# Adaptive-norm mixing block with product-key expert layer and final norm

A Trainium2 kernel in Tile, and a series of changes to it. Each change is traced through the code, then its result is given.

The kernel normalises and modulates 512 tokens, mixes them through projections with high and low float32r parts, and then evaluates a product-key expert layer. In the expert phase a Python loop over `CE = 124` weight chunks emits TensorE matmuls and interleaves generators: `searches_E` runs `topk_tile` per token tile, `gates_E` builds dense gates and stores them to the DRAM tiles `Gd[1]` to `Gd[3]`, and `dots` gathers expert rows. Token tile 0 and part of the work of the first `XB = 64` tokens of tile 1 go through row gathers, and the rest through dense chunks weighted by the stored gates. Counters such as `given`, `gready`, `bdone` and `sready` decide the order in which the generators emit instructions. Data dependencies and pool slots, several with one slot per tag (`g`, `ij`, `ps_t`), order what has been emitted.

## The inputs

The reference program's inputs, by name, type and shape:

~~~text
x: float32 [1, 512, 1024]
c: float32 [1, 1024]
w_ada: float32 [1, 1024, 6144]
b_ada: float32 [1, 6144]
norm1_g: float32 [1, 1024]
w_in: float32 [1, 1024, 2560]
conv_a_w: float32 [1, 3, 512]
conv_b_w: float32 [1, 4, 512]
conv_b_b: float32 [1, 512]
w_r: float32 [1, 8, 64, 64]
b_r: float32 [1, 8, 64]
w_i: float32 [1, 8, 64, 64]
b_i: float32 [1, 8, 64]
lru_lambda: float32 [1, 8, 64]
gn_a: float32 [1, 512]
gn_b: float32 [1, 512]
w_out: float32 [1, 1024, 1024]
norm2_g: float32 [1, 1024]
w_q: float32 [1, 1024, 1024]
sub_keys: float32 [1, 8, 2, 128, 64]
expert_u: float32 [1, 16384, 1024]
expert_v: float32 [1, 16384, 1024]
final_g: float32 [1024]
~~~

## The kernel

This version passes the check below. Parts that the changes do not touch are left out, as marked.

~~~python
from contextlib import ExitStack
from itertools import chain, cycle
import concourse.bass as bass
import concourse.tile as tile
from concourse import mybir
from concourse._compat import with_exitstack
F32 = mybir.dt.float32
FR = mybir.dt.float32r
F16 = mybir.dt.float16
I32 = mybir.dt.int32
U32 = mybir.dt.uint32
AF = mybir.ActivationFunctionType
OP = mybir.AluOpType
AX = mybir.AxisListType
T = 512
D = 1024
KB = 8
NT = 4
NE = 128
EPS = 1e-6
SMALL = {}
_off = 0
# ... lines 23 to 26 left out
NSMALL = _off
@with_exitstack
def block_kernel(ctx, tc, xT, small, w_ada1, w_ada, b_ada, w_in, w_r, w_i, w_out, w_q, keys, uT, u, v, final_g, out):
    nc = tc.nc
    PS = bass.MemoryType.PSUM
    const = ctx.enter_context(tc.tile_pool(name="const", bufs=1))
    persist = ctx.enter_context(tc.tile_pool(name="persist", bufs=1))
    wring = ctx.enter_context(tc.tile_pool(name="wring", bufs=2))
    dram = ctx.enter_context(tc.tile_pool(name="dram", bufs=1, space=bass.MemoryType.DRAM))
    def sm(name, lo=0, n=None):
        o, w = SMALL[name]
        return small_sb[:, o + lo:o + lo + (w if n is None else n)]
    small_sb = const.tile([128, NSMALL], F32, name="small_sb")
    nc.sync.dma_start(small_sb, small)
    boot = ExitStack()
    ii = boot.enter_context(tc.tile_pool(name="boot", bufs=1)).tile([128, 128], I32, name="ii")
    nc.gpsimd.iota(ii, pattern=[[1, 128]], base=0, channel_multiplier=-1)
    ident = const.tile([128, 128], F32, name="ident")
    nc.vector.tensor_scalar(ident, ii, 0.0, None, op0=OP.is_equal)
    boot.close()
    iota = const.tile([128, 128], F32, name="iota")
    nc.gpsimd.iota(iota, pattern=[[1, 128]], base=0, channel_multiplier=0, allow_small_or_imprecise_dtypes=True)
    const.tile([128, 24], F32, name="pad")
    ones = const.tile([128, 1], F32, name="ones")
    nc.vector.memset(ones, 1.0)
    sel2 = const.tile([128, XB], F32, name="sel2")
    nc.vector.tensor_add(sel2, ident[:, 0:XB], ident[:, XB:2 * XB])
    h2 = persist.tile([128, 2, KB, T], FR, name="h2")
    h2h, h2l = h2[:, 0], h2[:, 1]
    def load_w(src):
        raw = wring.tile([128, KB, 128], F32, name="wraw", bufs=WR)
        nc.sync.dma_start(raw, src)
        return raw
    def high(raw):
        hi = wring.tile([128, KB, 128], FR, name="whi", bufs=WB)
        nc.scalar.activation(hi, raw, AF.Copy)
        return hi
    def low(raw, hi):
        lo = wring.tile([128, KB, 128], FR, name="wlo", bufs=WB)
        nc.vector.tensor_sub(lo, raw, hi.bitcast(F32))
        return lo
    def split_w(raw):
        hi = high(raw)
        return hi, low(raw, hi)
    def mm3(ps, hi, lo, xh, xl, ks, first, last):
        for k in ks:
            nc.tensor.matmul(ps, hi[:, k, :], xh(k), start=first and k == ks[0], stop=False)
            nc.tensor.matmul(ps, hi[:, k, :], xl(k), start=False, stop=False)
            nc.tensor.matmul(ps, lo[:, k, :], xh(k), start=False, stop=last and k == ks[-1])
    pro = ExitStack()
    pers2 = pro.enter_context(tc.tile_pool(name="pers2", bufs=1))
    xs = pers2.tile([128, KB, T], F32, name="xs")
    for k in range(0, KB, 2):
        nc.sync.dma_start(xs[:, k:k + 2, :], xT[k * 128:(k + 2) * 128, :].rearrange("(k p) t -> p k t", p=128))
    keys_sb = pers2.tile([128, 8, 128], F32, name="keys_sb")
    psA = pro.enter_context(tc.tile_pool(name="psA", bufs=1, space=PS))
    psZ = pro.enter_context(tc.tile_pool(name="psZ", bufs=1, space=PS))
    sq_pool = pro.enter_context(tc.tile_pool(name="sq", bufs=2))
    adac = const.tile([128, 48], F32, name="adac")
    def rsqrt_small(dst, src, scale, n, seed=False):
        m = const.tile([128, 64], F32, name="rs_m")[:, :n]
        t = const.tile([128, 64], F32, name="rs_t")[:, :n]
# ... lines 89 to 103 left out
    ada_pool = adx.enter_context(tc.tile_pool(name="ada", bufs=2, side="right"))
    def ada_group(g):
        pr = psA.tile([128, T], F32, name="ps_row")
        nc.vector.memset(pr, 0.0)
        def piece(k, e, name="wada", bufs=3):
            wt = ada_pool.tile([128, 1024], F32, name=name, bufs=bufs)
            o = (g - 1) * 2048 + e * 1024
            nc.sync.dma_start(wt, w_ada[k * 128:(k + 1) * 128, o:o + 1024])
            return wt
        def row_mm(b, st, wt, first, last):
            nc.tensor.matmul(pr[32 * b:32 * b + 1, :], st, wt[:, (b % 2) * 512:(b % 2 + 1) * 512],
                             start=first, stop=last, skip_group_check=True)
# ... lines 116 to 131 left out
        row = ada_pool.tile([128, T], F32, name="row", bufs=2)
        nc.scalar.activation(row, pr, AF.Copy)
        pc = psA.tile([128, 4, 128], F32, name="ps_row")
# ... lines 135 to 141 left out
    cs = const.tile([128, KB], F32, name="cs")
    nc.scalar.activation(cs, sm("c"), AF.Silu)
    pst = psA.tile([128, NT], F32, name="ps_col")
    def stat(src, first, last):
        for t in range(NT):
            nc.tensor.matmul(pst[:, t:t + 1], src[:, t * 128:(t + 1) * 128], ones,
                             start=first and t == 0, stop=last and t == NT - 1, skip_group_check=True)
    sqs = []
    def sq_sum(k, split):
        if k == 0:
            sqs[:] = [pers2.tile([128, T], F32, name="sqa")]
# ... lines 153 to 155 left out
        sq = sq_pool.tile([128, T], F32, name="sq")
# ... lines 157 to 166 left out
    def rows_of(ps, rstd):
        for t in range(NT):
            nc.tensor.matmul(ps[:, t * 128:(t + 1) * 128], rstd[:, t:t + 1].to_broadcast([128, 128]), ident,
                             start=True, stop=True)
    for k in range(KB):
        sq_sum(k, False)
    rstd1 = const.tile([128, NT], F32, name="rstd1")
    rsqrt_small(rstd1, pst, 1.0 / D, NT)
    psr = psA.tile([128, T], F32, name="ps_rs")
    rows_of(psr, rstd1)
    a0 = ExitStack()
    ada0 = a0.enter_context(tc.tile_pool(name="ada0", bufs=12))
    xn1 = ada0.tile([128, KB, T], F32, name="xn1", bufs=1)
    def ada_quarter(j):
        pr = psZ.tile([128, 256], F32, name="ps_g", bufs=2)
        nc.vector.memset(pr, 0.0)
        for k2 in range(4):
            wt = ada0.tile([128, 2, 2, 256], F32, name="wada0")
# ... lines 185 to 188 left out
        row = ada0.tile([128, 256], F32, name="row0", bufs=2)
        nc.scalar.activation(row, pr, AF.Copy)
        pc = psA.tile([128, 2, 128], F32, name="ps_row")
# ... lines 192 to 201 left out
    A1 = const.tile([128, KB], F32, name="A1")
    h1h, h1l = h2h, h2l
    def modulate(t1, k, A, B, hh, hl, full=None):
        f = sq_pool.tile([128, T], F32, name="mfull")
        nc.vector.tensor_scalar(f, t1, A[:, k:k + 1], B[:, k:k + 1], op0=OP.mult, op1=OP.add)
        nc.scalar.activation(hh[:, k, :], t1, AF.Identity, scale=A[:, k:k + 1], bias=B[:, k:k + 1])
        nc.vector.tensor_sub(hl[:, k, :], f, hh[:, k, :].bitcast(F32))
        if full is not None:
            full(k, f)
# ... lines 211 to 219 left out
    sp = const.tile([128, 4], F32, name="sp")
    l4 = const.tile([128, 8, 4], F32, name="l4")
# ... lines 222 to 244 left out
    g2d = dram.tile([2, 512], F32, name="g2d")
    mx = ExitStack()
    mixp = mx.enter_context(tc.tile_pool(name="mixp", bufs=1))
    ybuf_h = mixp.tile([128, KB, T], FR, name="ybuf_h")
    ybuf_l = mixp.tile([128, KB, T], FR, name="ybuf_l")
    bdh = mixp.tile([128, KB, 128], FR, name="bdh")
    bdl = mixp.tile([128, KB, 128], FR, name="bdl")
    hmean = pers2.tile([128, 128], FR, name="sqa")
# ... lines 253 to 256 left out
    def ada_rest():
        bdr = wring.tile([128, KB, 128], F32, name="wraw", bufs=WR)
# ... lines 259 to 273 left out
    mix = mx.enter_context(tc.tile_pool(name="mix", bufs=1))
    hx = lambda k: h1h[:, k, :]
    lx = lambda k: h1l[:, k, :]
    def zblock(n, name):
# ... lines 278 to 285 left out
        ps = psZ.tile([128, T], F32, name=name, bufs=3)
# ... lines 287 to 289 left out
    def head_norm(y, c, g):
        sq = sq_pool.tile([128, T], F32, name="sq")
        nc.scalar.activation(sq, y, AF.Square)
        sqh = sq_pool.tile([128, T], FR, name="mt1")
        nc.scalar.activation(sqh, sq, AF.Copy)
        sql = sq_pool.tile([128, T], FR, name="mt1")
        nc.vector.scalar_tensor_tensor(sql, sq, EPS, sqh.bitcast(F32), op0=OP.add, op1=OP.subtract)
        ph = psA.tile([128, T], F32, name="ps_rs")
        nc.tensor.matmul(ph, hmean, sqh, start=True, stop=False)
        nc.tensor.matmul(ph, hmean, sql, start=False, stop=True)
        r0 = sq_pool.tile([128, T], F32, name="mfull")
        nc.scalar.activation(r0, ph, AF.Abs_reciprocal_sqrt)
        pr = sq_pool.tile([128, T], F32, name="sq")
# ... lines 303 to 305 left out
        yn = sq_pool.tile([128, T], F32, name="mfull")
# ... lines 307 to 309 left out
    xpad = mix.tile([128, T + 3], F32, name="xpad")
    nc.vector.memset(xpad[:, 0:3], 0.0)
    vpad = mix.tile([128, T + 2], F32, name="vpad")
    nc.vector.memset(vpad[:, 0:2], 0.0)
    pend = []
    for cb in range(4):
# ... lines 316 to 318 left out
        mt = lambda n: mix.tile([128, T], F32, name=n)
# ... lines 320 to 325 left out
        pg = psZ.tile([128, T], F32, name="ps_g", bufs=2)
        pi = psZ.tile([128, T], F32, name="ps_g", bufs=2)
        xch = mix.tile([128, T], FR, name="cg")
        nc.scalar.activation(xch, xc, AF.Copy)
        xcl = mix.tile([128, T], FR, name="acc")
# ... lines 331 to 360 left out
        y = mix.tile([128, T], F32, name="y", bufs=2)
# ... lines 362 to 364 left out
        cg = mix.tile([128, T], F32, name="cg")
# ... lines 366 to 369 left out
        acc = mix.tile([128, T], F32, name="acc")
# ... lines 371 to 374 left out
        y = mix.tile([128, T], F32, name="y", bufs=2)
# ... lines 376 to 378 left out
    pst = psA.tile([128, NT], F32, name="ps_col")
    kord = [4, 0, 5, 1, 6, 2, 7, 3]
    oraw = {0: load_w(w_out[0]), 1: load_w(w_out[1])}
    for m in range(KB):
# ... lines 383 to 385 left out
        ps = psZ.tile([128, T], F32, name="ps_z", bufs=3)
# ... lines 387 to 391 left out
    qp = pro.enter_context(tc.tile_pool(name="qp", bufs=2))
    x1d = dram.tile([T, D], F32, name="x1d")
    def x1_mm(i, bank=None):
        t, e = divmod(i, 2)
        pool, name, bufs = bank or (psZ, "ps_z", 3)
        pt = pool.tile([128, 4, 128], F32, name=name, bufs=bufs)
        for k in range(4):
            nc.tensor.transpose(pt[:, k, :], xs[:, 4 * e + k, t * 128:(t + 1) * 128], ident)
        return i, pt
    def x1_out(i, pt):
        t, e = divmod(i, 2)
        xn = qp.tile([128, T], F32, name="xn", bufs=4)
        nc.scalar.activation(xn, pt, AF.Copy)
        nc.gpsimd.dma_start(x1d[t * 128:(t + 1) * 128, e * 512:(e + 1) * 512], xn)
    rstd2 = const.tile([128, NT], F32, name="rstd2")
    rsqrt_small(rstd2, pst, 1.0 / D, NT, True)
    x1p = [x1_mm(0)]
    psr2 = psA.tile([128, T], F32, name="ps_rs")
# ... lines 410 to 414 left out
    A2 = const.tile([128, KB], F32, name="A2")
    nc.vector.scalar_tensor_tensor(A2, adac[:, 32:40], 1.0, sm("n2g"), op0=OP.add, op1=OP.mult)
    h2n = persist.tile([128, D], F32, name="h2n")
    sel = ctx.enter_context(tc.tile_pool(name="sel", bufs=1, side="right"))
    h2b = sel.tile([128, D], F32, name="h2b")
    ring = ctx.enter_context(tc.tile_pool(name="ring", bufs=1, side="right"))
    ND = T - 128
    NU = ND - XB
    h2f = [ring.tile([128, 2, NU], F32, name="act", bufs=RB // 2) for _ in range(KB // 2)]
    def full2(k, f):
        if k % 4 == 0:
            tp_cur[:] = [psZ.tile([128, 4, 128], F32, name="ps_g", bufs=2) for _ in range(2)]
        nc.tensor.transpose(tp_cur[0][:, k % 4, :], f[:, 0:128], ident)
        for e in range(2):
            nc.tensor.matmul(tp_cur[1][XB * e:XB * (e + 1), k % 4, :], f[:, 128:128 + XB], ident, start=True, stop=True)
        if k % 4 == 3:
            for dst, src in zip((h2n, h2b), tp_cur):
                nc.scalar.activation(dst[:, (k - 3) * 128:(k + 1) * 128], src, AF.Copy)
    tp_cur = []
    qraw = {0: load_w(w_q[0]), 1: load_w(w_q[1])}
    for k in range(KB):
        t1 = sq_pool.tile([128, T], F32, name="mt1")
# ... lines 437 to 441 left out
    scp = ep.enter_context(tc.tile_pool(name="scp", bufs=1, side="right"))
    top = scp.tile([128, NT, 8, 2, 16], F32, name="top")
    ti = scp.tile([128, NT, 8, 2, 16], U32, name="ti")
    scx = ExitStack()
    scs = scx.enter_context(tc.tile_pool(name="scs", bufs=1, side="right"))
    def top16(two, width, cost):
        reps = [scp.tile([128, 128], F32, name="rep", bufs=2)[:, :width] for _ in two]
# ... lines 449 to 461 left out
    def stage1(heads, tiles):
        for t in tiles:
            for h in heads:
                yield from top16([(top[:, t, h, c], ti[:, t, h, c], sc[h, c][:, t, :]) for c in range(2)], 128, 1000)
    qsp = {}
    early = chain(*(stage1([h], range(NT)) for h in range(HQ)))
    hd = lambda k: h2h[:, k, T - NU:]
    ld = lambda k: h2l[:, k, T - NU:]
    for h in range(8):
# ... lines 471 to 478 left out
        ps = psZ.tile([128, T], F32, name="ps_z", bufs=3)
        mm3(ps, hi, lo, lambda k: h2h[:, k, :], lambda k: h2l[:, k, :], range(KB), True, True)
        if h == 7:
            ps0 = psZ.tile([128, NU], F32, name="ps_z", bufs=3)
            mm3(ps0, *qsp[8], hd, ld, range(KB), True, True)
        qT = qp.tile([128, T], F32, name="qT")
        nc.scalar.activation(qT, ps, AF.Copy)
        pss = [psZ.tile([128, NT, 128], F32, name="ps_g", bufs=2) for c in range(2)]
        for t in range(NT):
            for c in range(2):
                nc.tensor.matmul(pss[c][:, t, :], qT[64 * c:64 * c + 64, t * 128:(t + 1) * 128],
# ... lines 490 to 492 left out
        for c in range(2):
            sc[h, c] = scs.tile([128, NT, 128], F32, name="sc", bufs=SCB)
# ... lines 495 to 497 left out
    act0 = ring.tile([128, 2, NU], F32, name="act", bufs=RB // 2)
# ... lines 499 to 501 left out
    NG = (T - 128) // 16
    Gd = {t: dram.tile([8, 128, 128, 16], F32, name=f"Gd{t}") for t in range(1, NT)}
    rowp = ctx.enter_context(tc.tile_pool(name="rowp", bufs=1))
    topk = ep.enter_context(tc.tile_pool(name="topk", bufs=1))
    psx = ExitStack()
    psE = psx.enter_context(tc.tile_pool(name="psE", bufs=1, space=PS, reuse_waits="tile"))
    st16 = topk.tile([128, 16], F16, name="st16")
    s16a, s16b = (scp.tile([128, 128], F32, name="rep", bufs=2)[:, 0:16] for _ in range(2))
# ... lines 510 to 515 left out
    io16 = topk.tile([128, 16], F16, name="io16")
    nc.vector.tensor_copy(io16, iota[:, :16])
    io2 = topk.tile([128, 128, 2], F16, name="io2")
    nc.vector.tensor_copy(io2, iota[:, :, None].to_broadcast([128, 128, 2]))
    zero = topk.tile([128, 8], F32, name="ssum").bitcast(I32)
    nc.gpsimd.memset(zero, 0)
    nc.gpsimd.indirect_dma_start(out=rowp.tile([128, D], F32, name="rows", bufs=GB_E)[:, :], out_offset=None, in_=u,
                                 in_offset=bass.IndirectOffsetOnAxis(ap=zero[:, 0:1], axis=0))
    idx_s = sel.tile([128, 128], I32, name="idx_s")
    g_s = sel.tile([128, 128], F32, name="g_s")
    selT = {}
    idx_b = sel.tile([128, XB], I32, name="idx_b")
    selB = sel.tile([128, XB], F32, name="selB")
    sijB = sel.tile([128, XB // 2, 2, 2], F16, name="sijB")
    ghB = sel.tile([128, XB // 2, 2], F16, name="ghB")
    peak = sel.tile([128, 32], F32, name="peak")
    def topk_tile(t):
        cand = topk.tile([128, 8, 16, 16], F16, name="oh").rearrange("p h a b -> p (h a b)").bitcast(F32)
# ... lines 534 to 539 left out
        tif = topk.tile([128, 8, 2, 16], F16, name="tif")
        nc.vector.tensor_copy(tif, ti[:, t])
        dif = topk.tile([128, 8, 16], F16, name="dif")
# ... lines 543 to 545 left out
        best = topk.tile([128, 8, 16], F32, name="best")
        pos = topk.tile([128, 8, 16], U32, name="pos")
        for h in range(0, 8, 2):
            yield from top16([(best[:, j], pos[:, j], cand[:, j, :]) for j in (h, h + 1)], 64, 700)
        g = g_s.rearrange("p (h k) -> p h k", h=8) if t == 0 else topk.tile([128, 8, 16], F32, name="g")
        nc.vector.tensor_sub(g, best, best[:, :, 0:1].to_broadcast([128, 8, 16]))
        msk = topk.tile([128, 8, 16], U32, name="msk")
# ... lines 553 to 557 left out
        pf = topk.tile([128, 8, 16], F16, name="pf")
# ... lines 559 to 561 left out
        ij = topk.tile([128, 2, 8, 16], F32, name="ij")
        for w in range(2):
            oh = topk.tile(shp, F16, name="oh")
            if w == 1:
                pf = topk.tile([128, 8, 16], F16, name="pf")
# ... lines 567 to 579 left out
            for n in (8, 4, 2):
                nc.vector.tensor_add(oh[:, :, :, 0:n], oh[:, :, :, 0:n], oh[:, :, :, n:2 * n])
            nc.vector.tensor_add(ij[:, w], oh[:, :, :, 0], oh[:, :, :, 1])
            yield 1400
        if t == 1:
            nc.vector.scalar_tensor_tensor(best, ij[:, 0], 128.0, ij[:, 1], op0=OP.mult, op1=OP.add)
            idf = best.rearrange("p h k -> p (h k)")
            for e in range(2):
                nc.vector.tensor_copy(idx_b[XB * e:XB * (e + 1), :], idf[0:XB, XB * e:XB * (e + 1)])
            sready.append(1)
            yield 900
        ssum = topk.tile([128, 8], F32, name="ssum")
        nc.vector.tensor_reduce(ssum, g, axis=AX.X, op=OP.add)
        nc.vector.reciprocal(ssum, ssum)
        nc.vector.tensor_mul(g, g, ssum[:, :, None].to_broadcast([128, 8, 16]))
        if t == 0:
            nc.vector.scalar_tensor_tensor(ij[:, 0], ij[:, 0], 128.0, ij[:, 1], op0=OP.mult, op1=OP.add)
            nc.vector.tensor_copy(idx_s, ij[:, 0].rearrange("p h k -> p (h k)"))
        else:
            yield None
            pt = psE.tile([128, 4, 128], F32, name="ps_t")
            for w in range(2):
                nc.tensor.transpose(pt[:, w, :], ij[:, w].rearrange("p h k -> p (h k)"), ident)
            nc.tensor.transpose(pt[:, 2, :], g.rearrange("p h k -> p (h k)"), ident)
            yield None
            sij = topk.tile([128, 64, 2, 2], F16, name="selT", bufs=2)
            paired = lambda ap: ap.rearrange("p (a b) -> p a b", b=2)
            for w in range(2):
                nc.scalar.activation(sij[:, :, w, :], paired(pt[:, w, :]), AF.Copy)
            gh = topk.tile([128, 64, 2], F16, name="gh", bufs=2)
            nc.scalar.activation(gh, paired(pt[:, 2, :]), AF.Copy, scale=GS)
            gl = topk.tile([128, 128], F32, name="gl", bufs=2)
            nc.vector.scalar_tensor_tensor(paired(gl), paired(pt[:, 2, :]), GS, gh, op0=OP.mult, op1=OP.subtract)
            selT[t] = (sij, gh, gl)
            if t == 1:
                for w in range(2):
                    nc.scalar.activation(sijB[:, :, w, :], paired(pt[:, w, 0:XB]), AF.Copy)
                nc.scalar.activation(selB, pt[:, 2, 0:XB], AF.Copy)
        yield 1200
        gready[t] = cur[0] + 1
    def gates_prep(sl, t0):
        oh = topk.tile([128, 8, 128], F32, name="oh8", bufs=2)
# ... lines 622 to 629 left out
        ig = topk.tile([128, 2, 4, 128, 2], F16, name="igh", bufs=2)
        lazy.append((ig[:, 0], of[:, :, 0], gh[:, a0][:, :, None, :].to_broadcast([128, 4, 128, 2])))
        lows.append((of, ig, gl, t0))
        return of, ig
    lows, lazy = [], []
    def settle():
        while lazy:
            o, a, b = lazy.pop(0)
            nc.vector.tensor_tensor(o, a, b, op=OP.mult)
    def gates_low(n):
        for _ in range(n):
            if lows:
                of, ig, gl, t0 = lows[0]
                k = next(low_k)
                nc.scalar.activation(ig[:, 1, k // 2, :, k % 2], of[:, k // 2, 0, :, k % 2], AF.Copy,
                                     scale=gl[:, t0 + k:t0 + k + 1])
                if k == 7:
                    lows.pop(0)
    low_k = cycle(range(8))
    def gates_mm(oh, ig, k0):
        pg = psE.tile([128, 4, 128], F32, name="ps_gt", bufs=4)
        for k in range(4):
            a, b = divmod(k0 + k, 2)
            for w in range(2):
                nc.tensor.matmul(pg[:, k, :], oh[:, a, 1, :, b], ig[:, w, a, :, b], start=w == 0, stop=w == 1)
        return pg
    gst = {}
    def gates_out(t, t0, pg, scale):
        gq, q4 = divmod(t0 // 4, 4)
        if q4 == 0:
            gst[t] = stgp[0].tile([128, 128, 16], F32, name="stg", bufs=2)
        if scale is None:
            nc.scalar.activation(gst[t][:, :, q4 * 4:q4 * 4 + 4], pg.rearrange("p t n -> p n t"), AF.Copy, scale=1.0 / GS)
        else:
            for k in range(4):
                nc.scalar.activation(gst[t][:, :, q4 * 4 + k], pg[:, k, :], AF.Copy, scale=scale[:, t0 + k:t0 + k + 1])
        if q4 == 3:
            stores.append((t, gq, gst[t]))
    gpre, gpost, stores = [], [], []
    def gates_store():
        while stores:
            t, gq, st = stores.pop()
            for e in (1, 0):
                eng = nc.scalar if (t, gq) == (1, 3) else nc.sync
                eng.dma_start(Gd[t][gq][:, 64 * e:64 * e + 64, :], st[:, 64 * e:64 * e + 64, :])
    def gates_step(item):
        settle()
        if item is not None:
            t, sl, t0, scale = item
            gpre.append((t, t0, scale, gates_prep(sl, t0)))
        gates_store()
        for _ in range(len(gpost)):
            gates_out(*gpost.pop(0))
        if len(gpre) > (item is not None):
            t, t0, scale, (oh, ig) = gpre.pop(0)
            for k0 in range(0, 8, 4):
                gpost.append((t, t0 + k0, gates_mm(oh, ig, k0), scale))
                pe[0] += GPE
    def gates_tile(t, groups, sl, scale=None):
        for t0 in range(groups[0] * 16, groups[-1] * 16 + 16, 8):
            gates_low(8)
            gates_step((t, sl, t0, scale))
            ac[0] += 4080 if scale is None else 4600
            given["g"] += 2
            yield 1780
    stgp = []
    sready = []
    cur, gready, gopen = [0], {}, []
    def searches_E():
        heads = range(HQ, 8)
        yield from stage1(heads, [1])
        yield from topk_tile(1)
        while not gopen:
            yield None
        for t in (2, 3, 0):
            yield from topk_tile(t)
        sready.append(0)
    def rest_E():
        yield from stage1(range(HQ, 8), [2, 0, 3])
        scx.close()
        stgp.append(ep.enter_context(tc.tile_pool(name="stgp", bufs=1, side="right")))
        gopen.append(cur[0])
    def gates_E():
        for t in range(1, NT):
            while gready.get(t, NE) > cur[0]:
                yield None
            yield from gates_tile(t, range(4 if t == 1 else 0, 8), selT[t])
        while len(bdone) < XB:
            yield None
        yield None
        act_p = topk.tile([128, 8, 16], F32, name="g").rearrange("p a b -> p (a b)")
        nc.vector.memset(act_p, 0.0)
        for e in range(2):
            es = slice(XB * e, XB * (e + 1))
            nc.scalar.activation(act_p[es, es], act_b[es, :], AF.Gelu)
        yield None
        pt = psE.tile([128, 4, 128], F32, name="ps_t")
        nc.tensor.matmul(pt[:, 0, 0:XB], act_p, sel2, start=True, stop=True)
        unit = topk.tile([128, 2, 8, 16], F32, name="ij")[:, 0].rearrange("p h k -> p (h k)")[:, 0:XB]
        yield None
        nc.vector.tensor_mul(selB, pt[:, 0, 0:XB], selB)
        yield None
        nc.tensor.transpose(pt[0:XB, 1, :], selB, ident)
        yield None
        hi_, lo_, mag, inv = (peak[0:XB, i:i + 1] for i in (0, 8, 16, 24))
        nc.vector.tensor_reduce(hi_, pt[0:XB, 1, :], axis=AX.X, op=OP.max)
        nc.vector.tensor_reduce(lo_, pt[0:XB, 1, :], axis=AX.X, op=OP.min)
        nc.vector.scalar_tensor_tensor(mag, lo_, -1.0, hi_, op0=OP.mult, op1=OP.max)
        nc.vector.tensor_scalar(mag, mag, 1.0 / GS, 1e-30, op0=OP.mult, op1=OP.max)
        nc.vector.reciprocal(inv, mag)
        yield None
        for i, src in enumerate((mag, inv)):
            nc.tensor.matmul(pt[:, 2 + i, 0:XB], src.to_broadcast([XB, 128]), ident[0:XB, 0:XB], start=True, stop=True)
        yield None
        nc.vector.tensor_mul(selB, pt[:, 3, 0:XB], selB)
        paired = lambda ap: ap.rearrange("p (a b) -> p a b", b=2)
        nc.scalar.activation(unit, pt[:, 2, 0:XB], AF.Copy)
        nc.scalar.activation(ghB, paired(selB), AF.Copy)
        nc.vector.tensor_sub(paired(selB), paired(selB), ghB)
        yield None
        yield from gates_tile(1, range(XB // 16), (sijB, ghB, selB), unit)
        while gpre or gpost or stores:
            gates_low(8)
            gates_step(None)
            yield None
    acts = sel.tile([128, 128], F32, name="acts")
    act_b = sel.tile([128, XB], F32, name="act_b")
    bdone = []
    rows = {}
    late = []
    taken = [0]
    def row_tile():
        taken[0] += 1
        if late and taken[0] > late[1] and taken[0] % 6 == 2:
            return late[0].tile([128, D], F32, name="rows2")
        return rowp.tile([128, D], F32, name="rows", bufs=GB_E)
    def ahead():
        return 6 if late and taken[0] > late[1] + 6 else GB_E
    def gath(table, idxs, k, key):
        if key not in rows:
            r = row_tile()
            nc.gpsimd.indirect_dma_start(out=r[:, :], out_offset=None, in_=table,
                                         in_offset=bass.IndirectOffsetOnAxis(ap=idxs[:, k:k + 1], axis=0))
            rows[key] = r
    usteps = [(idx_b, h2b, act_b, k) for k in range(XB)] + [(idx_s, h2n, acts, k) for k in range(128)]
    half = [slice(0, 64), slice(64, 128)]
    def coef_gelu(e):
        nc.scalar.activation(acts[:, half[e]], acts[:, half[e]], AF.Gelu)
    def coef_gate(e):
        nc.vector.tensor_mul(acts[:, half[e]], acts[:, half[e]], g_s[:, half[e]])
    def dots():
        for n, (_, hn, dst, k) in enumerate(usteps):
            for m in range(n, min(n + ahead() - 1, len(usteps))):
                while m >= XB and len(sready) < 2:
                    yield None
                gath(u, usteps[m][0], usteps[m][3], m)
            scr = rowp.tile([128, D], F16, name="scr")
            nc.vector.scalar_tensor_tensor(scr, rows.pop(n), 1.0, hn, op0=OP.mult, op1=OP.mult,
                                           accum_out=dst[:, k:k + 1])
            settle()
            bdone.append(n)
            if n == XB + 66:
                coef_gelu(0)
# ... lines 793 to 795 left out
    def sums():
        for k in range(128):
            for kk in range(k, min(k + ahead() - 1, 128)):
                gath(v, idx_s, kk, kk)
            if k == 0:
                nc.vector.tensor_scalar(ys, rows.pop(k), acts[:, 0:1], None, op0=OP.mult)
            else:
                nc.vector.scalar_tensor_tensor(ys, rows.pop(k), acts[:, k:k + 1], ys, op0=OP.mult, op1=OP.add)
            if k == 3:
                coef_gelu(1)
# ... lines 806 to 808 left out
    jobs = [("u", c) for c in range(CE)]
    for n in range(NE):
        jobs.append(("v", n))
        if CE + n < NE:
            jobs.append(("u", CE + n))
    wraw, whi, wlo = {1: qraw[9]}, {}, {}
    v0 = max(CE - RB + 3, 0) // 8 * 8 + 8
    vorder = list(range(v0, NE)) + list(range(v0))
    def w_load(k):
        if k < len(jobs):
            kind, i = jobs[k]
            if 5 <= k < FN:
                raw = wring.tile([128, KB, 128], FR, name=("wlo", "whi")[k % 2], bufs=WB).bitcast(F32)
                nc.sync.dma_start(raw, uT[i])
                wraw[k] = raw
                return
            if k >= K5 and (k - K5) % 5 == 4:
                wraw[k] = gp.tile([128, KB, 128], F32, name="raw5")
                nc.sync.dma_start(wraw[k], uT[i] if kind == "u" else
                                  v[vorder[i] * 128:(vorder[i] + 1) * 128, :].rearrange("p (k e) -> p k e", k=KB))
                return
            wraw[k] = load_w(uT[i] if kind == "u" else
                             v[vorder[i] * 128:(vorder[i] + 1) * 128, :].rearrange("p (k e) -> p k e", k=KB))
    def w_high(k):
        if FN <= k < len(jobs):
            whi[k] = high(wraw[k])
    def w_low(k):
        if FN <= k < len(jobs):
            wlo[k] = low(wraw.pop(k), whi[k])
            settle()
    loaded = [4]
    def w_ahead(k):
        while loaded[0] < k + (5 if k < K5 - 5 else 6):
            loaded[0] += 1
            w_load(loaded[0])
    def weights(k):
        w_ahead(k)
        w_low(k + 2)
    act = {0: act0}
    Ad = dram.tile([NE // 2, 128, 2 * NU], F32, name="Ad")
    def spill(q):
        nc.sync.dma_start(Ad[q], act[q].rearrange("p c t -> p (c t)"))
        act[q] = None
    unread = []
    def u_evict():
        if unread:
            c, ps = unread.pop()
            if c % 2 == 0:
                act[c // 2] = ring.tile([128, 2, NU], F32, name="act", bufs=RB // 2)
            nc.scalar.activation(act[c // 2][:, c % 2], ps, AF.Gelu)
    def u_chunk(k, pool):
        c = jobs[k][1]
        if c:
            ps = pool.tile([128, NU], F32, name="ps_act", bufs=3 if pool is psE else 2)
# ... lines 863 to 868 left out
            u_evict()
            unread.append((c, ps))
        q = c // 2 - RB // 2 + 2
        if c % 2 == 0 and 0 <= q < v0 // 2:
# ... lines 873 to 878 left out
    def load_g16(m, t):
        if m not in g16:
            if m % 32:
                big = g16[16] if m > 16 else persist.tile([128, 32, 16, 16], F32, name="h2")[:, 0:NG]
# ... lines 883 to 887 left out
        for k in range(0, 16, 8):
            cc = vorder[m + k]
            if k == 0 and vorder[m + 8] == cc + 8:
                nc.sync.dma_start(g16[m][:, 8 * t - 8:8 * t], Gd[t][:, :, cc:cc + 16, :].rearrange("g j i t -> j g i t"))
                return
            nc.sync.dma_start(g16[m][:, 8 * t - 8:8 * t, k:k + 8],
                              Gd[t][:, :, cc:cc + 8, :].rearrange("g j i t -> j g i t"))
    def v_gates(n):
        if n >= NE or n in gdone:
            return
        gdone.add(n)
        cc = vorder[n]
        if n < 16 and n % 8 == 0:
            gt = gt8[:, n // 8]
            for t in (2, 3, 1):
                nc.sync.dma_start(gt[:, 8 * t - 8:8 * t], Gd[t][:, :, cc:cc + 8, :].rearrange("g j i t -> j g i t"))
            for k in range(0, 8, 2):
                gbuf[n + k] = gt[:, :, k:k + 2, :]
        for t in range(1, NT):
            m = n + (8 - t if n < 16 else 13 - 3 * t)
            if m >= 16 and m % 16 == 0 and m < NE:
                load_g16(m, t)
    def v_act(q):
        if q < NE // 2:
            c = vorder[2 * q] // 2
            if act[c] is None:
                act[c] = ring.tile([128, 2, NU], F32, name="act", bufs=RB // 2)
                nc.sync.dma_start(act[c].rearrange("p c t -> p (c t)"), Ad[c])
    def v_gated(q):
        if q < NE // 2:
            cf = vp.tile([128, 2, ND], F32, name="cf", bufs=1)
# ... lines 919 to 925 left out
            ch = vp.tile([128, 2, ND], FR, name="ch", bufs=2)
            nc.scalar.activation(ch, cf, AF.Copy)
            coef[q] = (cf, ch)
    def v_rest(q):
        if q < NE // 2:
            cf, ch = coef[q]
            cl = vp.tile([128, 2, ND], FR, name="cl", bufs=2)
            nc.vector.tensor_sub(cl, cf, ch.bitcast(F32))
            coef[q] = (ch, cl)
# ... lines 935 to 937 left out
    late_k = {}
    asleep = {"s": 0, "r": 0, "g": 0, "d": NE}
    given = {"s": 0, "r": 0, "g": 0, "d": 0}
    KD = CE - XE - 1
    first = []
    def turn(k):
        awake = [g for g in "gsrd" if g in gens and asleep[g] <= k]
        if "d" in awake and (given["d"] >= DR * (k + 1 - first[0]) + DX * max(k - late_k.get("g", k), 0) or k >= CE - QU or xd > k % 2):
            awake.remove("d")
        if gopen and "g" in gens:
            gt = 96 * (k + 1 - gopen[0]) / (KD - KG - gopen[0])
            if "g" in awake and given["g"] < gt and ac[0] < pe[0] + AD:
                return "g"
            if "s" in awake and (given["g"] < gt or given["s"] < NS * (k - gopen[0]) / (SE * (KD - gopen[0]))):
                return "s"
        elif "s" in awake:
# ... lines 954 to 966 left out
    for k in range(CE):
        weights(k)
        u_chunk(k, psE)
        w_high(k + 3)
        gates_low(8)
        cur[0] = k
        if sready and not first:
            first.append(k + 4)
            asleep["d"] = k + 4
            for m in range(GB_E - 1):
                gath(u, usteps[m][0], usteps[m][3], m)
        ac[0] = max(ac[0], pe[0] - LEAD)
        dve[0] = max(dve[0], RHO * pe[0] - LEAD - (HEAD if k < 9 else 0))
        xd = 0
        while dve[0] < RHO * pe[0] or k == KD:
            g = turn(k)
            if k == KD:
                g = next((g for g in "sg" if g in gens), None)
                if "s" not in gens and len(bdone) < XB:
# ... lines 986 to 998 left out
            xd += g == "d"
            if g == "g" and k < KD:
                asleep[g] = k + 1
            if gopen or g == "d":
                given[g] += {"g": 0, "d": 1}.get(g, n)
        if k == KD:
            ep.close()
            vp = ctx.enter_context(tc.tile_pool(name="vp", bufs=2, reuse_waits="tile"))
            gp = ctx.enter_context(tc.tile_pool(name="gp", bufs=1, reuse_waits="tile"))
            late[:] = [gp, taken[0] + 10]
            gt8 = vp.tile([128, 2, NG, 8, 16], F32, name="gt", bufs=1)
# ... lines 1010 to 1017 left out
    psP = ctx.enter_context(tc.tile_pool(name="psP", bufs=1, space=PS, reuse_waits="tile"))
    accs = [[psP.tile([128, 512], F32, name=f"acc{b}{e}") for e in range(2)] for b in range(3)]
    def v_half(n, b, e):
        hi, lo, ch, cl = vsp[n]
        es = slice(e * 512, (e + 1) * 512)
        bs = slice(b * 128, (b + 1) * 128)
        nc.tensor.matmul(accs[b][e], ch[:, bs], hi[:, es], start=n == 0, stop=False)
        nc.tensor.matmul(accs[b][e], ch[:, bs], lo[:, es], start=False, stop=False)
        nc.tensor.matmul(accs[b][e], cl[:, bs], hi[:, es], start=False, stop=n == NE - 1)
    def v_chunk(n, b):
        hi, lo, ch, cl = vsp[n]
        bs = slice(b * 128, (b + 1) * 128)
        for st, mv, first, last in ((ch, hi, n == 0, False), (ch, lo, False, False), (cl, hi, False, n == NE - 1)):
            for e in range(2):
                nc.tensor.matmul(accs[b][e], st[:, bs], mv[:, e * 512:(e + 1) * 512], start=first, stop=last)
    vsp = {}
    ys = gp.tile([128, D], F32, name="ys")
    sum_gen = sums()
    bro = lambda ap, n: bass.AP(tensor=ap.tensor, offset=ap.offset, ap=[[0, 128], [1, n]])
    frow = []
    def final_rows():
        gt = fin[:, 0]
        for i, src in enumerate((bro(g2d, D), bro(b_ada[:, 5 * D:], D), bro(final_g, D))):
            nc.sync.dma_start(gt[:, i, :], src)
            frow.append(gt[:, i, :])
        nc.vector.tensor_add(frow[0], frow[0], frow[1])
    sparse = chain(dot_gen, sum_gen)
    steps, done = len(usteps) - len(bdone) + 128, 0
    for k in range(CE, len(jobs)):
# ... lines 1047 to 1052 left out
        else:
# ... lines 1054 to 1060 left out
            vsp[n] = [w.pop(k).rearrange("p k e -> p (k e)") for w in (whi, wlo)] + [c[:, e] for c in coef[q]]
            if n < NE - VT:
                for b in range(3):
                    v_chunk(n, b)
# ... lines 1065 to 1068 left out
        if kind == "v":
            paced = n + 1 + UV * min(n + 1, NE - CE)
            share = min(paced / (NE - VE + UV * (NE - CE)), 1) * (steps + 0.31 * (NE - RB)) - 0.31 * max(n + 1 - RB, 0)
            while done < share and next(sparse, None):
                done += 1
    fin = vp.tile([128, 2, 3, D], F32, name="gt", bufs=1)
# ... lines 1075 to 1079 left out
    for t in (1, 2, 3, 0):
        x1s[t] = wring.tile([128, KB, 128], F32, name="wraw", bufs=WR).rearrange("p k e -> p (k e)")
        nc.sync.dma_start(x1s[t], x1d[t * 128:(t + 1) * 128, :])
    def final(t):
        x1 = x1s[t]
        y = ys if t == 0 else yt[:, t - 1, :]
        ss = gp.tile([128, 2], F32, name="ss", bufs=2)
# ... lines 1087 to 1092 left out
        rs = gp.tile([128, 1], F32, name="rs", bufs=2)
        rsqrt_small(rs, ss[:, 0:1], 1.0 / D, 1)
        for e in range(2):
            es = slice(e * 512, (e + 1) * 512)
            nc.vector.scalar_tensor_tensor(y[:, es], y[:, es], rs, fgr[:, es], op0=OP.mult, op1=OP.mult)
            nc.sync.dma_start(out[t * 128:(t + 1) * 128, es], y[:, es])
    for b in range(3):
        for e in range(2):
            for n in range(NE - VT, NE):
                v_half(n, b, e)
            next(sparse, None)
# ... lines 1104 to 1108 left out
XB = 64
GS = 32768.0
GPE = 460
FN = 12
DX = 0.3
FPE = 4400
SE = 0.65
AD = 500
LEAD = 3500
RHO = 1.0
VE = 1
KG = 4
HEAD = 0
NS = 56000
DS = 1.0
XD = 2
CE = 124
K5 = CE + 1
GB_E = 5
DR = 1.25
QU = 6
UV = 0.86
RB = 32
ZL = 1
XE = 5
WB = 4
WR = 4
SCB = 8
HQ = 4
VT = 3
def arrays(I):
    import numpy as np
    C = np.ascontiguousarray
# ... lines 1142 to 1166 left out
def kernel(**inputs):
    import numpy as np
    import concourse.bacc as bacc
    from concourse.bass_utils import run_bass_kernel_spmd as run
    nc = bacc.Bacc("TRN2", target_bir_lowering=False, num_devices=1)
    A = arrays({k: np.asarray(a) for k, a in inputs.items()})
    args = {n: nc.dram_tensor(f"in_{n}_dram", a.shape, mybir.dt.from_np(a.dtype), kind="ExternalInput").ap()
            for n, a in A.items()}
    o = nc.dram_tensor("out_0_dram", (T, D), F32, kind="ExternalOutput").ap()
# ... lines 1176 to 1180 left out
~~~

## The check

Each version is built for the chip and then run in the instruction-level simulator with its race detector on. The run must end, and the outputs must be finite and agree with the reference within bounds. A version can fail by a data race (a PSUM bank conflict among them), a semaphore race, a deadlock, NaN or inf, wrong values, a read of memory that it has not written, or a refusal by the build. The simulator fills memory that was never written with NaN and refuses most reads of bytes that still belong to an earlier tile. Tile gives a tile its slot at its first write; tiles of one tag take their slots in the order in which the code first writes them, while other ready work may be reordered; a deadlock over slots is found when the kernel is built.

## Change 1, to the kernel above

~~~diff
--- before.py
+++ after.py
@@ -670,7 +670,7 @@
         while stores:
             t, gq, st = stores.pop()
             for e in (1, 0):
-                eng = nc.scalar if (t, gq) == (1, 3) else nc.sync
+                eng = nc.scalar if (t, gq) == (3, 7) else nc.sync
                 eng.dma_start(Gd[t][gq][:, 64 * e:64 * e + 64, :], st[:, 64 * e:64 * e + 64, :])
     def gates_step(item):
         settle()
@@ -701,16 +701,17 @@
         yield from topk_tile(1)
         while not gopen:
             yield None
-        for t in (2, 3, 0):
+        for t in (2, 0, 3):
             yield from topk_tile(t)
-        sready.append(0)
+            if t == 0:
+                sready.append(0)
     def rest_E():
         yield from stage1(range(HQ, 8), [2, 0, 3])
         scx.close()
         stgp.append(ep.enter_context(tc.tile_pool(name="stgp", bufs=1, side="right")))
         gopen.append(cur[0])
     def gates_E():
-        for t in range(1, NT):
+        for t in (1, 2):
             while gready.get(t, NE) > cur[0]:
                 yield None
             yield from gates_tile(t, range(4 if t == 1 else 0, 8), selT[t])
@@ -748,6 +749,9 @@
         nc.vector.tensor_sub(paired(selB), paired(selB), ghB)
         yield None
         yield from gates_tile(1, range(XB // 16), (sijB, ghB, selB), unit)
+        while gready.get(3, NE) > cur[0]:
+            yield None
+        yield from gates_tile(3, range(8), selT[3])
         while gpre or gpost or stores:
             gates_low(8)
             gates_step(None)
@@ -899,7 +903,7 @@
         cc = vorder[n]
         if n < 16 and n % 8 == 0:
             gt = gt8[:, n // 8]
-            for t in (2, 3, 1):
+            for t in (2, 1, 3):
                 nc.sync.dma_start(gt[:, 8 * t - 8:8 * t], Gd[t][:, :, cc:cc + 8, :].rearrange("g j i t -> j g i t"))
             for k in range(0, 8, 2):
                 gbuf[n + k] = gt[:, :, k:k + 2, :]
@@ -945,7 +949,7 @@
         if "d" in awake and (given["d"] >= DR * (k + 1 - first[0]) + DX * max(k - late_k.get("g", k), 0) or k >= CE - QU or xd > k % 2):
             awake.remove("d")
         if gopen and "g" in gens:
-            gt = 96 * (k + 1 - gopen[0]) / (KD - KG - gopen[0])
+            gt = 96 * ((k + 1 - gopen[0]) / (KD - KG - gopen[0])) ** GP
             if "g" in awake and given["g"] < gt and ac[0] < pe[0] + AD:
                 return "g"
             if "s" in awake and (given["g"] < gt or given["s"] < NS * (k - gopen[0]) / (SE * (KD - gopen[0]))):
@@ -1112,7 +1116,8 @@
 FN = 12
 DX = 0.3
 FPE = 4400
-SE = 0.65
+SE = 0.8
+GP = 1.25
 AD = 500
 LEAD = 3500
 RHO = 1.0
@@ -1125,7 +1130,7 @@
 CE = 124
 K5 = CE + 1
 GB_E = 5
-DR = 1.25
+DR = 1.4
 QU = 6
 UV = 0.86
 RB = 32
~~~

The change runs `topk_tile(3)` after `topk_tile(0)`, moves tile 3's gates behind tile 1's `sijB` groups, and retunes queue choice, load order and pacing. Two things are to be checked: whether `act_p` and `unit` can take the single `g` and `ij` slots wherever `topk_tile(3)` then stands, and whether all of `Gd[3]` is stored before `v_gates` and `load_g16` read it.

With `GB_E = 5`, `dots` looks ahead to `m = 64` at `n = 61` and stops there while `len(sready) < 2`. So `bdone` reaches 64 only after `topk_tile(0)` is over, and `topk_tile(3)` starts in the resume that ends it. Before `act_p` stand 24 of 48 gate steps. The power 1.25 puts 48 of 96 at 57% of the gate window, while `SE = 0.8` spreads the searches' own allowance, tile 3 last, over 80% of theirs. No line orders `act_p` against `topk_tile(3)`, and with this pacing it can come between that tile's write of `g` and its transposes.

The one `g` slot is then tile 3's until `nc.tensor.transpose(pt[:, 2, :], g.rearrange("p h k -> p (h k)"), ident)`. That transpose writes tile 3's `ps_t`, which also has one slot. `gates_E` writes its own `ps_t` one `yield None` after the memset, so it is first in the tag's order. Its matmul reads `act_p`, whose memset waits for `g`: the circle is closed. `unit` can repeat it over `ij`, but is first written five `yield None` lines after that matmul.

For `Gd[3]`, 16 steps of 8 tokens make 8 stored groups. The build stops before this matters.

Verdict: it deadlocks.

Result: the version deadlocked.

~~~text
DeadlockException: Deadlock detected!
Tile g_6646 (needed by I-6647, InstMemset from kernel.py::722) is waiting for a slot of tag 'g' (without tag= or offset=, a tile's tag is its name) of pool 'topk' (bufs=1); all of that tag's slots are held by g_6548.
Tile rows_6824 (needed by I-6827, InstDMACopy from kernel.py::775) is waiting for a slot of tag 'rows' (without tag= or offset=, a tile's tag is its name) of pool 'rowp' (bufs=5); all of that tag's slots are held by rows_6560, rows_6601, rows_6607, rows_6695, rows_6736.
Tile wraw_6701 (needed by I-6702, InstDMACopy from kernel.py::58) is waiting for a slot of tag 'wraw' (without tag= or offset=, a tile's tag is its name) of pool 'wring' (bufs=4); all of that tag's slots are held by wraw_6511, wraw_6566, wraw_6613, wraw_6652.
[cut]
~~~

## Change 2, to the kernel above

~~~diff
--- before.py
+++ after.py
@@ -670,7 +670,7 @@
         while stores:
             t, gq, st = stores.pop()
             for e in (1, 0):
-                eng = nc.scalar if (t, gq) == (1, 3) else nc.sync
+                eng = nc.scalar if (t, gq) == (3, 7) else nc.sync
                 eng.dma_start(Gd[t][gq][:, 64 * e:64 * e + 64, :], st[:, 64 * e:64 * e + 64, :])
     def gates_step(item):
         settle()
@@ -701,23 +701,24 @@
         yield from topk_tile(1)
         while not gopen:
             yield None
-        for t in (2, 3, 0):
+        for t in (2, 0, 3):
             yield from topk_tile(t)
-        sready.append(0)
+            if t == 0:
+                sready.append(0)
     def rest_E():
         yield from stage1(range(HQ, 8), [2, 0, 3])
         scx.close()
         stgp.append(ep.enter_context(tc.tile_pool(name="stgp", bufs=1, side="right")))
         gopen.append(cur[0])
     def gates_E():
-        for t in range(1, NT):
+        for t in (1, 2):
             while gready.get(t, NE) > cur[0]:
                 yield None
             yield from gates_tile(t, range(4 if t == 1 else 0, 8), selT[t])
         while len(bdone) < XB:
             yield None
         yield None
-        act_p = topk.tile([128, 8, 16], F32, name="g").rearrange("p a b -> p (a b)")
+        act_p = h2b[:, 0:128]
         nc.vector.memset(act_p, 0.0)
         for e in range(2):
             es = slice(XB * e, XB * (e + 1))
@@ -748,6 +749,9 @@
         nc.vector.tensor_sub(paired(selB), paired(selB), ghB)
         yield None
         yield from gates_tile(1, range(XB // 16), (sijB, ghB, selB), unit)
+        while gready.get(3, NE) > cur[0]:
+            yield None
+        yield from gates_tile(3, range(8), selT[3])
         while gpre or gpost or stores:
             gates_low(8)
             gates_step(None)
@@ -899,7 +903,7 @@
         cc = vorder[n]
         if n < 16 and n % 8 == 0:
             gt = gt8[:, n // 8]
-            for t in (2, 3, 1):
+            for t in (2, 1, 3):
                 nc.sync.dma_start(gt[:, 8 * t - 8:8 * t], Gd[t][:, :, cc:cc + 8, :].rearrange("g j i t -> j g i t"))
             for k in range(0, 8, 2):
                 gbuf[n + k] = gt[:, :, k:k + 2, :]
@@ -945,7 +949,7 @@
         if "d" in awake and (given["d"] >= DR * (k + 1 - first[0]) + DX * max(k - late_k.get("g", k), 0) or k >= CE - QU or xd > k % 2):
             awake.remove("d")
         if gopen and "g" in gens:
-            gt = 96 * (k + 1 - gopen[0]) / (KD - KG - gopen[0])
+            gt = 96 * ((k + 1 - gopen[0]) / (KD - KG - gopen[0])) ** GP
             if "g" in awake and given["g"] < gt and ac[0] < pe[0] + AD:
                 return "g"
             if "s" in awake and (given["g"] < gt or given["s"] < NS * (k - gopen[0]) / (SE * (KD - gopen[0]))):
@@ -1112,7 +1116,8 @@
 FN = 12
 DX = 0.3
 FPE = 4400
-SE = 0.65
+SE = 0.8
+GP = 1.25
 AD = 500
 LEAD = 3500
 RHO = 1.0
@@ -1125,7 +1130,7 @@
 CE = 124
 K5 = CE + 1
 GB_E = 5
-DR = 1.25
+DR = 1.4
 QU = 6
 UV = 0.86
 RB = 32
~~~

The change puts tile 3 last in `topk_tile` and gate order, retunes the pacing, and places `act_p` in the first 128 columns of `h2b` instead of a `g` tile. Two things are to be checked: whether `unit` can take the single `ij` slot without a cyclic wait on `topk_tile(3)`, and whether every `dots` step that reads `h2b` precedes the memset of `act_p`.

`unit` is named beside the first matmul into `pt`, but it gets its `ij` slot at its first write, `nc.scalar.activation(unit, pt[:, 2, 0:XB], AF.Copy)`, five `yield None` lines later. Below `KD` each resume sets `asleep[g] = k + 1`, so `pt` stays live over five chunks while `searches_E` goes on. `bdone` lets this sequence begin after `topk_tile(0)`. The pacing curve reaches it at about 57% of the gate window, with the searches' allowance spread over 80% of theirs, so `topk_tile(3)` can write its `ij` before `unit` is first written and its transposes after `pt` is.

Tags `ij` and `ps_t` have one slot each. Tile 3's `ij` holds the first until `nc.tensor.transpose(pt[:, w, :], ...)` has read it. That transpose needs a `ps_t` slot, held by the `pt` of `gates_E` until its readers finish. One of those readers is the activation that writes `unit`, and it waits for `ij`. Two slots are each held for the other.

Of the `dots` steps, 0 to 63 alone read `h2b`, and `while len(bdone) < XB` places the memset of `act_p` after all of them. That place holds.

Verdict: it deadlocks.

Result: the version deadlocked.

~~~text
DeadlockException: Deadlock detected!
Tile ps_t_6864 (needed by I-6865, InstMatmult from kernel.py::602) is waiting for a slot of tag 'ps_t' (without tag= or offset=, a tile's tag is its name) of pool 'psE' (bufs=1); all of that tag's slots are held by ps_t_6684.
Tile ij_6686 (needed by I-6914, InstActivation from kernel.py::747) is waiting for a slot of tag 'ij' (without tag= or offset=, a tile's tag is its name) of pool 'topk' (bufs=1); all of that tag's slots are held by ij_6558.
Tile rows_6996 (needed by I-6999, InstDMACopy from kernel.py::775) is waiting for a slot of tag 'rows' (without tag= or offset=, a tile's tag is its name) of pool 'rowp' (bufs=5); all of that tag's slots are held by rows_6823, rows_6868, rows_6874, rows_6924, rows_6989.
[cut]
~~~

## Change 3, to the kernel above

~~~diff
--- before.py
+++ after.py
@@ -670,7 +670,7 @@
         while stores:
             t, gq, st = stores.pop()
             for e in (1, 0):
-                eng = nc.scalar if (t, gq) == (1, 3) else nc.sync
+                eng = nc.scalar if (t, gq) == (3, 7) else nc.sync
                 eng.dma_start(Gd[t][gq][:, 64 * e:64 * e + 64, :], st[:, 64 * e:64 * e + 64, :])
     def gates_step(item):
         settle()
@@ -701,23 +701,24 @@
         yield from topk_tile(1)
         while not gopen:
             yield None
-        for t in (2, 3, 0):
+        for t in (2, 0, 3):
             yield from topk_tile(t)
-        sready.append(0)
+            if t == 0:
+                sready.append(0)
     def rest_E():
         yield from stage1(range(HQ, 8), [2, 0, 3])
         scx.close()
         stgp.append(ep.enter_context(tc.tile_pool(name="stgp", bufs=1, side="right")))
         gopen.append(cur[0])
     def gates_E():
-        for t in range(1, NT):
+        for t in (1, 2):
             while gready.get(t, NE) > cur[0]:
                 yield None
             yield from gates_tile(t, range(4 if t == 1 else 0, 8), selT[t])
         while len(bdone) < XB:
             yield None
         yield None
-        act_p = topk.tile([128, 8, 16], F32, name="g").rearrange("p a b -> p (a b)")
+        act_p = h2b[:, 0:128]
         nc.vector.memset(act_p, 0.0)
         for e in range(2):
             es = slice(XB * e, XB * (e + 1))
@@ -725,7 +726,7 @@
         yield None
         pt = psE.tile([128, 4, 128], F32, name="ps_t")
         nc.tensor.matmul(pt[:, 0, 0:XB], act_p, sel2, start=True, stop=True)
-        unit = topk.tile([128, 2, 8, 16], F32, name="ij")[:, 0].rearrange("p h k -> p (h k)")[:, 0:XB]
+        unit = h2b[:, 128:128 + XB]
         yield None
         nc.vector.tensor_mul(selB, pt[:, 0, 0:XB], selB)
         yield None
@@ -748,6 +749,9 @@
         nc.vector.tensor_sub(paired(selB), paired(selB), ghB)
         yield None
         yield from gates_tile(1, range(XB // 16), (sijB, ghB, selB), unit)
+        while gready.get(3, NE) > cur[0]:
+            yield None
+        yield from gates_tile(3, range(8), selT[3])
         while gpre or gpost or stores:
             gates_low(8)
             gates_step(None)
@@ -899,7 +903,7 @@
         cc = vorder[n]
         if n < 16 and n % 8 == 0:
             gt = gt8[:, n // 8]
-            for t in (2, 3, 1):
+            for t in (2, 1, 3):
                 nc.sync.dma_start(gt[:, 8 * t - 8:8 * t], Gd[t][:, :, cc:cc + 8, :].rearrange("g j i t -> j g i t"))
             for k in range(0, 8, 2):
                 gbuf[n + k] = gt[:, :, k:k + 2, :]
@@ -945,7 +949,7 @@
         if "d" in awake and (given["d"] >= DR * (k + 1 - first[0]) + DX * max(k - late_k.get("g", k), 0) or k >= CE - QU or xd > k % 2):
             awake.remove("d")
         if gopen and "g" in gens:
-            gt = 96 * (k + 1 - gopen[0]) / (KD - KG - gopen[0])
+            gt = 96 * ((k + 1 - gopen[0]) / (KD - KG - gopen[0])) ** GP
             if "g" in awake and given["g"] < gt and ac[0] < pe[0] + AD:
                 return "g"
             if "s" in awake and (given["g"] < gt or given["s"] < NS * (k - gopen[0]) / (SE * (KD - gopen[0]))):
@@ -1112,7 +1116,8 @@
 FN = 12
 DX = 0.3
 FPE = 4400
-SE = 0.65
+SE = 0.8
+GP = 1.25
 AD = 500
 LEAD = 3500
 RHO = 1.0
@@ -1125,7 +1130,7 @@
 CE = 124
 K5 = CE + 1
 GB_E = 5
-DR = 1.25
+DR = 1.4
 QU = 6
 UV = 0.86
 RB = 32
~~~

The change puts tile 3 last in `topk_tile` and gate order, retunes the pacing, and places both `act_p` and `unit` in columns of `h2b`. Two things are to be checked: whether all `dots` steps that read `h2b` are issued before `act_p` and `unit` overwrite it, and whether `selT[3]` and its gates are complete in time for `Gd[3]` to be stored before `ep.close()`.

`usteps` pairs `h2b` with steps 0 to 63 and `h2n` with all later ones. `dots` appends to `bdone` after each step's `scalar_tensor_tensor`, and `gates_E` writes `act_p` only past `while len(bdone) < XB`. `act_p` takes columns 0 to 127 and `unit` 128 to 191, so they are disjoint, and the write-after-read dependency orders both behind the 64 dots. `sel` belongs to `ctx`, so `unit` outlives `ep.close()`.

From `act_p` to `unit`, `gates_E` now shares only `ps_t` among the one-slot tags with `topk_tile(3)`. Its `pt` depends on `act_p`, `sel2`, `selB`, `ident` and `peak`, none from `topk`, so no `topk` slot that tile 3 holds keeps it from being freed. Tile 3's `selT`, `gh` and `gl` reuse tile 1's slots, whose readers precede `act_p`.

`topk_tile(3)` sets `gready[3]` to `cur[0] + 1`, with the searches' allowance of `NS` complete at 80% of their window, which leaves chunks before `KD` for the wait on it to end. `gates_tile(3, range(8), selT[3])` then emits 16 steps, 8 groups. At `KD` the loop takes `"s"` before `"g"`, and `gates_E` ends only with `gpre`, `gpost` and `stores` empty, ahead of `ep.close()`.

Verdict: it passes the check.

Result: the version passed the check.

## Change 4, on top of change 3

~~~diff
--- before.py
+++ after.py
@@ -749,9 +749,6 @@
         nc.vector.tensor_sub(paired(selB), paired(selB), ghB)
         yield None
         yield from gates_tile(1, range(XB // 16), (sijB, ghB, selB), unit)
-        while gready.get(3, NE) > cur[0]:
-            yield None
-        yield from gates_tile(3, range(8), selT[3])
         while gpre or gpost or stores:
             gates_low(8)
             gates_step(None)
~~~

The change removes from `gates_E` the wait on `gready` for tile 3 and the `gates_tile` call that follows it, leaving the final drain loop as it was. Two things are to be checked: whether the drain loop still finishes every item left in `gpre`, `gpost` and `stores`, and whether each part of `Gd[3]` that `v_gates` and `load_g16` read is written by some store.

After `gates_tile(1, range(XB // 16), ...)` the list `gpre` holds the item with `t0 = 56`, `gpost` the halves 48 and 52, and `stores` tile 1's group 2. The first drain pass calls `gates_low(8)`, settles, stores group 2, evacuates 48 and 52 and emits the matmuls for 56 and 60. The second evacuates these, and `t0 // 4 = 15` gives `q4 == 3`, so tile 1's group 3 enters `stores`. The third stores it and all three lists are empty. The drain finishes what it is given.

Stores go to `Gd[t]` for the `t` of an item passed to `gates_step`, and items come only from `gates_tile`. Its calls are now `for t in (1, 2)` and tile 1's first groups. No item carries 3, so none of the 8 groups of `Gd[3]` is stored, although `topk_tile(3)` still fills `selT[3]`.

`v_gates` still runs `for t in (2, 1, 3)` and at `n = 0` copies `Gd[3][:, :, cc:cc + 8, :]` into `gt8`. That whole slice was never written, so the simulator supplies NaN. Without that fill, tokens 384 to 511 would be weighted by values that no store wrote.

Verdict: it produces NaN or inf.

Result: the version produced NaN or inf.

~~~text
NonfiniteError: Gd3_2614 has 131072 nan elements, 100%
~~~
